# A change to a kernel

A Trainium2 kernel in raw Bass. Each change is traced through the code before it is run; then its result is given, and at the end why.

## The inputs

From the reference program:

~~~python
D_MODEL = 1024
BATCH = 1
SEQ = 512
DEPTH = 1
MEM_LEN = 256
HG_HEADS = 4
HG_KEY_DIM = 128
HG_VAL_DIM = 128
HG_KW = HG_HEADS * HG_KEY_DIM
HG_VW = HG_HEADS * HG_VAL_DIM
HG_CHUNK = 64
ATT_Q_HEADS = 8
ATT_KV_HEADS = 2
ATT_GROUP = ATT_Q_HEADS // ATT_KV_HEADS
ATT_HEAD_DIM = 64
ATT_QW = ATT_Q_HEADS * ATT_HEAD_DIM
ATT_KVW = ATT_KV_HEADS * ATT_HEAD_DIM
WINDOW = 128
ATT_BLOCK = 128
ROPE_THETA = 500000.0
ROT_DIM = ATT_HEAD_DIM // 4
MEM_HEADS = 4
MEM_HEAD_DIM = D_MODEL // MEM_HEADS
D_FF = 2816
CONV_WIDTH = 3
NORM_EPS = 1e-6
IN_SPLITS = (HG_KW, HG_KW, HG_KW, HG_VW, HG_VW, ATT_QW, ATT_KVW, ATT_KVW, D_MODEL, D_MODEL)
IN_COLS = sum(IN_SPLITS)
SPLIT_IDX = [int(c) for c in np.cumsum(IN_SPLITS)[:-1]]
CHUNK = 64
Q_BLOCK = 128
EPS = 1e-6
MLA_HEADS = 8
MLA_NOPE = 64
MLA_ROPE = 32
MLA_V = 64
MLA_Q_RANK = 384
MLA_KV_RANK = 256
ROPE_BASE = 10000.0
MLA_WIDTH = MLA_HEADS * MLA_V
DSA_HEADS = 8
DSA_HEAD_DIM = 64
DSA_WIDTH = DSA_HEADS * DSA_HEAD_DIM
def setup_inputs(seed=0):
    out = dict(first_inputs(seed))
    for name, value in second_inputs(seed + 1).items():
        if name != "x":
            out[name + "_2"] = value
    return out
def setup_inputs(seed=0):
    import zlib
    import numpy as np
    out = dict(_drawn_inputs(seed))
    spreads = {}
    factors = {'norm_mix': 4.625,
     'lower_bounds': 3.299,
     'hg_norm': 6.87,
     'attn_sink': 8.0,
     'norm_mem': 8.0,
     'norm_mem_kv': 8.0,
     'norm_ffn': 3.68,
     'conv_b': 8.0,
     'final_norm': 2.766,
     'norm_g_2': 4.432,
     'g_q_lat_2': 8.0,
     'g_kv_lat_2': 8.0}
    for name, (base, spread) in spreads.items():
        noise = np.random.default_rng([zlib.crc32(name.encode()), seed]).standard_normal(out[name].shape)
        drawn = base * np.exp(spread * noise) if base else spread * noise
        out[name] = __import__('jax').numpy.asarray(drawn.astype(out[name].dtype))
    for name, factor in factors.items():
        out[name] = (out[name] * factor).astype(out[name].dtype)
    return out
~~~

## The kernel

This version passes the check below. Parts that the changes do not touch are left out, as marked.

~~~python
from contextlib import ExitStack
import numpy as np
import concourse.bass as bass
from concourse import mybir
F32, F32R, I32 = mybir.dt.float32, mybir.dt.float32r, mybir.dt.int32
ACT = mybir.ActivationFunctionType
ALU = mybir.AluOpType
AX = mybir.AxisListType
P = 128
S = 512
ST = S // P
D = 1024
DC = D // P
# ... lines 14 to 33 left out
IDX_HEADS = 8
IDX_SCALE = 32 ** -0.5
IDXW_SCALE = IDX_HEADS ** -0.5
TOPK = 128
REL_BUCKETS = 32
REL_MAX = 128
TOEP = 640
BLK = 8
RAW = 4
SPL = 2
# ... lines 44 to 53 left out
STREAM = [
    ("head0", HEAD), ("head1", HEAD), ("head2", HEAD), ("head3", HEAD), ("q_a", [1] * 4),
    ("q_turn", [0] * 2), ("k_a", [1]), ("q_turn2", [0] * 2), ("g_first", [1]), ("v_a", [1, 0]),
    ("k_turn", [0]), ("g_rest", [1] * 3),
# ... lines 58 to 65 stand in the diff
FIRST, ENDS = {}, []
_slots = 0
for _name, _need in STREAM:
    FIRST[_name] = len(ENDS)
# ... lines 70 to 76 stand in the diff
        at[name] = n
        n += count
    return at, n
def q_turn(c):
# ... lines 81 to 83 left out
SPLIT, _ = running([("mix", DC), ("rec", 4), ("att", 4), ("merged", DC), ("memory", DC), ("mem", DC),
                    ("mem_out", DC), ("ffn", DC), ("hidden", FC), ("mix2", DC), ("q_lat", 3),
                    ("c_kv", 2), ("y_a", 4), ("y_b", 4), ("merged2", DC)])
NORMS = ["mix", "memory", "mem", "ffn", "final", "mix2", "q_lat", "c_kv", "out"]
CHUNKS = {n: {"q_lat": 3, "c_kv": 2}.get(n, DC) for n in NORMS}
# ... lines 89 to 95 stand in the diff
ROTATE, _ = running([("first", 5), ("second", 3)])
def band(i):
    return max(0, i - 1), min(ST, i + 2)
def causal(i):
    return 0, i + 1
KINDS = {
    "window": dict(heads=[0, 4, 1, 5, 2, 6, 3, 7], keys=band, per_round=8, banks=1, out="att", group=2),
    "memory": dict(heads=list(range(MEM_HEADS)), keys=lambda i: (0, 2), per_round=4, banks=2, out="mem_out", group=1),
    "mla": dict(heads=list(range(8)), keys=causal, per_round=8, banks=1, out="y_a", group=2),
# ... lines 105 to 142 left out
NORM_LAG = 1
VEC, VEC_COLS = running([
    ("norm_mix", 8), ("norm_mem", 8), ("norm_mem_kv", 8), ("norm_ffn", 8), ("final_norm", 8),
    ("norm_g_2", 8), ("final_g_2", 8), ("g_q_lat_2", 3), ("g_kv_lat_2", 2), ("hg_norm", 4),
# ... lines 147 to 153 stand in the diff
def build(nc, stream, xT, memT, pos, vecs, ident_d, const_r, const_a, const_d, sink_d, relb_d, gvec, x1_d, outT):
    with ExitStack() as ctx:
        def sem(name):
            return ctx.enter_context(nc.semaphore(name))
        top = [1152]
        def aligned(size=512):
            step = 128 if size >= 512 else 32
            return -(-top[0] // step) * step
        def place(name, shape, dt=F32, at=None):
            size = 4 * int(np.prod(shape[1:]))
            off = aligned(size) if at is None else at
            assert off + size <= 229344, (name, off + size)
            if at is None:
                top[0] = off + size
            return nc.alloc_sbuf_tensor_at(name, shape, dt, offset=off)
        hT0 = top[0]
        hT = place("hT", [P, DC, S])
        nH = place("nH", [P, DC, S], F32R)
        nL = place("nL", [P, DC, S], F32R)
        ring = place("ring", [P, RAW, BLK * P])
        wH = place("wH", [P, SPL, BLK * P], F32R)
        wL = place("wL", [P, SPL, BLK * P], F32R)
        ident = place("ident", [P, P])
# ... lines 177 to 218 left out
        top[0] = gla0
# ... lines 220 to 233 left out
        top[0] = OVER
# ... lines 235 to 247 left out
        top[0] = OVER
# ... lines 249 to 259 left out
        top[0] = OVER
        cD = place("cD", [P, COLS_D])
        selm = place("selm", [P, 9 * P])
        wtok = place("wtok", [P, ST, IDX_HEADS])
# ... lines 264 to 271 stand in the diff
        dx = place("dx", [P, 4, S])
        dPT = place("dPT", [P, 2, ST, S])
        d0 = top[0]
        top[0] = late0
        qlat = place("qlat", [P, 3, S])
        ckv = place("ckv", [P, 2, S])
        qlH = place("qlH", [P, 3, S], F32R)
        qlL = place("qlL", [P, 3, S], F32R)
        ckH = place("ckH", [P, 2, S], F32R)
        ckL = place("ckL", [P, 2, S], F32R)
        qi = place("qi", [P, 2, S], at=d0 + 4 * (4 + 2 + 4 + 2 + 4 + 4 + 6) * S)
        assert top[0] <= d0
        top[0] = d0
        qn = place("qn", [P, 4, S])
        qp = place("qp", [P, 2, S])
        kn = place("kn", [P, 4, S])
        kpz = place("kpz", [P, 2, S])
        vA = place("vA", [P, ST, S])
        za = place("za", [P, 4, S])
# ... lines 291 to 297 stand in the diff
        vB = place("vB", [P, ST, S], at=hT0)
        zb = place("zb", [P, 4, S], at=hT0 + 16 * S)
        top[0] = d0
        toep = place("toep", [P, 4, S])
# ... lines 302 to 304 left out
        sgD = place("sgD", [P, 2, S], at=rl0)
# ... lines 306 to 309 left out
        pair = [ctx.enter_context(nc.psum_tensor(f"pair{i}", [P, 2 * S], F32)) for i in range(4)]
        def bank(b):
            return pair[b // 2][:, S * (b % 2):S * (b % 2) + S]
# ... lines 313 to 321 left out
        def c_d(name, a, b):
            return cD[:, AT_D[name] + a:AT_D[name] + b]
        landed = [sem(f"landed{i}") for i in range(RAW)]
        high_done = sem("high_done")
        split_done = sem("split_done")
        multiplied = sem("multiplied")
        freed = [sem("freed0"), sem("freed1")]
        phase = sem("phase")
        ld_vec, ld_a, ld_pos, ld_mem, ld_d, ld_toep, st_gvec, st_out = (
            sem(n) for n in ("ld_vec", "ld_a", "ld_pos", "ld_mem", "ld_d", "ld_toep", "st_gvec", "st_out"))
        ones_set, borders, angle_s, angle_c, tables, lb_diff, lb_exp = (
            sem(n) for n in ("ones_set", "borders", "angle_s", "angle_c", "tables", "lb_diff", "lb_exp"))
        ld_late = [sem(f"ld_late{h}") for h in range(4)]
        ld_x = [sem(f"ld_input{i}") for i in range(DC // 2)]
        half_done = sem("half_done")
        ld_r, st_x1, ld_x1 = sem("ld_r"), sem("st_x1"), sem("ld_x1")
        dve_own = sem("dve_own")
        sq_made, sq_added, sum_done, std_made, r_made = (
            sem(n) for n in ("sq_made", "sq_added", "sum_done", "std_made", "r_made"))
        v_turned = sem("v_turned")
        nt_made, nh_made, nl_made = sem("nt_made"), sem("nh_made"), sem("nl_made")
        sg_made = sem("sg_made")
        x1_made, y_made = sem("x1_made"), sem("y_made")
        rot_done, rot_used, rotated = sem("rot_done"), sem("rot_used"), sem("rotated")
# ... lines 346 to 352 stand in the diff
        conv_made, fsg_made = sem("conv_made"), sem("fsg_made")
        a_sc, a_max, a_neg, a_exp, a_prob, a_turn, a_pt, a_pv = (
            sem("a_" + n) for n in ("sc", "max", "neg", "exp", "prob", "turn", "pt", "pv"))
        t_sc, t_relu, t_acc = sem("t_sc"), sem("t_relu"), sem("t_acc")
        gv_done, gv_out = sem("gv_done"), sem("gv_out")
        gains_made, eps_set, uh_made, ul_made = (sem(n) for n in ("gains_made", "eps_set", "uh_made", "ul_made"))
        def out_of_bank(eng, g):
            eng.wait_ge(freed[g % 2], g // 2 + 1)
        block = ctx.enter_context(nc.Block())
        @block.sync
        def _(sp):
            for c in range(0, DC, 2):
                sp.dma_start(hT[:, c:c + 2, :], xT[:, c:c + 2, :]).then_inc(ld_x[c // 2], 16)
            slots = stream.rearrange("(n r) p m -> n r p m", r=RAW)
            for r in range(RAW):
# ... lines 368 to 377 stand in the diff
            pool.memset(tick[:, :], 0.0).then_inc(ones_set, 1)
            pool.wait_ge(ones_set, 2)
            def split(r, turn_, n, used):
                pool.wait_ge(landed[r], 16 * turn_)
                if used is not None:
                    pool.wait_ge(multiplied, used)
                pool.tensor_tensor(tick[:, 1:2], tick[:, 0:1], tick[:, 0:1], ALU.add).then_inc(high_done, 1)
                pool.tensor_scalar(wH[:, r % SPL, :], ring[:, r, :], 1.0, 0.0, ALU.mult, ALU.add).then_inc(high_done, 1)
                pool.wait_ge(high_done, 2 * n)
                pool.tensor_tensor(wL[:, r % SPL, :], ring[:, r, :], wH[:, r % SPL, :].bitcast(F32),
# ... lines 388 to 396 stand in the diff
            n_slot, n_phase = [0], [0]
            def past_phase():
                n_phase[0] += 1
# ... lines 400 to 403 left out
            def norm_sum(name, width=S):
                pe.wait_ge(sq_added, ADDED[name] + CHUNKS[name] - 1)
                if NORMS.index(name):
                    pe.wait_ge(std_made, NORMS.index(name))
                mm(bank(7)[:, :width], ones[:, :], sums[:, :width], start=True, stop=True).then_inc(sum_done, 1)
            def open_slot():
                r = n_slot[0] % SPL
                n_slot[0] += 1
                pe.wait_ge(split_done, n_slot[0])
# ... lines 413 to 425 left out
            def project(stage, c0, n, xs, width=S, inputs=None):
                for c in range(c0, c0 + n):
                    out = open_bank(FIRST[stage] + c)[:, :width]
                    for k, x in enumerate(xs):
                        if k % BLK == 0:
                            r = open_slot()
                        if inputs == "unscaled" and c == c0:
                            pe.wait_ge(ul_made, k + 1)
                        elif inputs is not None and c == c0:
                            pe.wait_ge(nl_made, SPLIT[inputs] + k + 1)
                        last = three(out, weight(r, k % BLK), x, k == 0, k == len(xs) - 1)
                        if k % BLK == BLK - 1 or k == len(xs) - 1:
                            last.then_inc(multiplied, 1)
            def turn_chunk(stage, raw, at, k, tiles=ST):
                out_of_bank(pe, FIRST[stage] + raw)
                out = open_bank(FIRST[stage] + at)
                for t in range(tiles):
                    cs = slice(P * t, P * t + P)
                    last = nc.tensor.transpose(out[:, cs], vraw[:, k % 2, cs], ident[:, :])
                last.then_inc(v_turned, 1)
# ... lines 446 to 451 left out
            def halves(stage, first, n_slots, k_n, xs, then=None):
                for s in range(n_slots):
                    g = FIRST[stage] + first(s)
                    r = open_slot()
                    for half in range(2):
                        out = open_bank(g + half)
                        for k in range(k_n):
                            last = three(out, weight(r, k_n * half + k), xs[k], k == 0, k == k_n - 1)
                        if half == 0:
                            last.then_inc(half_done, 1)
# ... lines 462 to 468 stand in the diff
                    out = open_bank(at)
# ... lines 470 to 476 stand in the diff
                    project(f"head{h}", j, 1, n_parts, inputs="mix" if h + j == 0 else None)
                else:
                    turn_chunk(f"head{h}", 3, 4, TURNED[f"head{h}"])
# ... lines 480 to 489 left out
            def recurrence(beside):
# ... lines 491 to 493 left out
                def turn_logs(h):
# ... lines 495 to 497 left out
                    for d in range(2):
                        for i in range(ST):
                            cs = slice(P * i, P * i + P)
                            last = nc.tensor.transpose(bank(2 + d)[:, cs], lf[:, d, cs], ident[:, :])
                    last.then_inc(lf_turned, 1)
                def cross_decays(h):
# ... lines 504 to 506 left out
                    for i in range(ST):
                        cs = slice(P * i, P * i + P)
# ... lines 509 to 526 left out
                def tile_scores(h, i):
# ... lines 528 to 531 left out
                    for l in range(LEVELS):
                        cs = slice(P * l, P * l + P)
                        mm(pair[3][:, cs], X[:, n % 2, 1, cs], X[:, n % 2, 0, cs], start=True, stop=True)
                    cs = slice(P * i, P * i + P)
                    if i == 0:
                        pe.wait_ge(k_made, h + 1)
                    mm(pair[3][:, P * LEVELS:], kfb[:, cs], qT[:, h, cs], start=True, stop=True).then_inc(sc_done, 1)
                def cross_scores(h):
# ... lines 540 to 542 left out
                    for j in range(ST):
                        if h and j == ST - 1:
                            pe.wait_ge(o_out, h)
                        out, cs, t = bank(2 + (j + 1) % ST), slice(P * j, P * j + P), j ^ 1
# ... lines 547 to 604 left out
            def attention(name, terms, value, probs, turned, beside=lambda s: None, tail=lambda n: None):
                kind = KINDS[name]
                units, u0, n, group = kind["units"], kind["first"], len(kind["units"]), kind["group"]
# ... lines 608 to 633 left out
                def weigh(js):
# ... lines 635 to 639 left out
                    for bk in range(banks):
                        out = bank(6 + (rnd % 2 if banks == 1 else bk))
                        for n_t, (t, qs) in enumerate(kind["serves"]):
                            for j in js:
                                w, rows = value(kind["heads"][j], t, bk)
# ... lines 645 to 687 left out
            n_parts = parts(nH, nL, DC)
# ... lines 689 to 722 left out
            def window_terms(h, i, keys):
                rows = slice(64 * (h // 4), 64 * (h // 4) + 64)
                return [(qa[rows, h % 4, P * i:P * i + P], ka[rows, keys])]
            def window_value(h, t, bk):
                rows = slice(64 * (h // 4), 64 * (h // 4) + 64)
                return va[:, t, rows], rows
            def rec_beside(s):
                if s == 0:
                    pe.wait_ge(nl_made, SPLIT["rec"] + 4)
# ... lines 732 to 750 left out
            pe.wait_ge(nl_made, SPLIT["memory"] + DC)
# ... lines 752 to 777 left out
            norm_sum("final")
            mm(bank(6), ones[:, :], sums2[:, :], start=True, stop=False)
            mm(bank(6), eps[:, :], sums[:, :], start=False, stop=True).then_inc(sum_done, 1)
            project("q_lat", 1, 2, u_parts)
            project("c_kv", 0, 2, u_parts)
            pe.wait_ge(ld_d, 32)
            rows = slice(0, REL_BUCKETS)
# ... lines 785 to 814 stand in the diff
                if stage == "v_b":
                    values(stage, j)
                else:
                    project(stage, j, 1, n_parts)
            def dsa_beside(s):
                for (stage, j), a, b in dsa_pieces(s):
                    if stage == "v_b":
# ... lines 822 to 831 left out
            def mla_terms(h, i, keys):
                qs = slice(P * i, P * i + P)
                rows = head_rows(h)
# ... lines 835 to 854 left out
        def _(act):
            A = nc.scalar.activation
# ... lines 857 to 869 left out
            def copy_out(stage, c, dst, cols=None, scale=1.0):
                b, free = product(stage, c)
                A(dst, b if cols is None else cols(b), ACT.Copy, scale=scale).then_inc(free, 1)
            def squares(name, x, ready, width=S, chunks=None):
                for c in range(CHUNKS[name]) if chunks is None else chunks:
# ... lines 875 to 881 left out
                    A(sq[:, a % 2, :width] if c else sums[:, :width], x[:, c, :], ACT.Square).then_inc(sq_made, 1)
# ... lines 883 to 888 left out
            def norm(name, x, ready):
                squares(name, x, ready)
                deviation(name)
            def raw_out(stage, at, k, width=S):
                copy_out(stage, at, vraw[:, k % 2, :width], lambda b: b[:, :width])
            def turned_out(stage, at, k, dst, width=S, scale=1.0, few=P):
                act.wait_ge(v_turned, k + 1)
                copy_out(stage, at, dst, lambda b: b[:, :width].rearrange("p (t k) -> p t k", k=P)[:, :, :few], scale)
# ... lines 897 to 909 left out
            def sigmoids(stage, chunks):
                for c in chunks:
                    b, _ = product(stage, c)
                    y = SILU[stage] + c
                    if c >= 2:
                        out_of_bank(act, FIRST[stage] + c - 2)
                    A(sgb[:, y % 2, :], b, ACT.Sigmoid).then_inc(sg_made, 1)
# ... lines 917 to 1038 left out
            def mix_out(stage, k, sg, before=None):
                if k % 4 < 2:
                    c, ring = 2 * (k // 4) + k % 4, sg.shape[1]
# ... lines 1042 to 1136 left out
            for j in range(FC):
# ... lines 1138 to 1140 left out
                A(sgb[:, j % 2, :], cv[:, j % 2, :], ACT.Sigmoid).then_inc(fsg_made, 1)
# ... lines 1142 to 1145 left out
            for c in range(DC):
                out_of_bank(act, FIRST["down"] + c)
                A(uH[:, c, :], hT[:, c, :], ACT.Copy, scale=g12[:, c:c + 1]).then_inc(uh_made, 1)
                for n, total in ((0, sums), (1, sums2)):
# ... lines 1150 to 1155 left out
                    A(sq[:, a % 2, :] if c else total[:, :], hT[:, c, :], ACT.Square,
                      scale=vcol("final_norm", c) if n else 1.0).then_inc(sq_made, 1)
            act.dma_start(cD[:, :], const_d).then_inc(ld_d, 16)
            act.dma_start(relb[:, :], relb_d).then_inc(ld_d, 16)
            act.wait_ge(sum_done, NORMS.index("mix2") + 1)
            A(std[:, :], bank(6), ACT.Sqrt, scale=1.0 / D, bias=EPS * EPS).then_inc(std_made, 1)
            act.wait_ge(r_made, NORMS.index("final") + 1)
            A(std[:, :], bank(7), ACT.Sqrt, scale=1.0 / D, bias=EPS).then_inc(std_made, 1)
# ... lines 1164 to 1198 stand in the diff
                for c in range(2):
                    raw_out("ukv_v", 4 * s + c, TURNED["ukv_v"] + 2 * s + c)
                for c in range(2):
                    h = 2 * s + c
                    turned_out("ukv_v", 4 * s + 2 + c, TURNED["ukv_v"] + h, vA[:, :, P * h:P * h + P])
            barrier()
            act.wait_ge(st_x1, 16)
            act.dma_start(gvec, gv[:, None, :].broadcast_to([8, P, TOEP])).then_inc(st_gvec, 16)
# ... lines 1207 to 1219 left out
            def load_bias(h, done):
                act.dma_start(toep[:, h % 4, :], bass.AP(gvec.tensor, h * P * TOEP + P - 1, [[TOEP - 1, P], [1, S]])).then_inc(done, 16)
# ... lines 1222 to 1233 left out
            act.dma_start(hT[:, :, :], x1_d).then_inc(ld_x1, 16)
            merge("b_mix", sgD, mg2H, "merged2", "a_mix")
            norm("out", hT, residual("out2"))
            for c in range(DC):
                act.wait_ge(y_made, c + 1)
                act.dma_start(outT[:, c, :], hT[:, c, :]).then_inc(st_out, 16)
            act.wait_ge(st_out, 16 * DC)
        @block.vector
        def _(dve):
# ... lines 1243 to 1256 left out
            def open_split(name, c, width=S):
                k = SPLIT[name] + c
                if k >= 2:
                    dve.wait_ge(nl_made, k - 1)
                return nt[:, k % 2, :width]
            def low(name, c, hi, lo, width=S):
                k = SPLIT[name] + c
                dve.wait_ge(nh_made, k + 1)
                V.tensor_tensor(lo[:, c, :], nt[:, k % 2, :width], hi[:, c, :].bitcast(F32),
                                ALU.subtract).then_inc(nl_made, 1)
            def accumulate(name, c, width=S):
# ... lines 1268 to 1271 left out
                V.tensor_tensor(sums[:, :width], sums[:, :width], sq[:, a % 2, :width], ALU.add).then_inc(sq_added, 1)
            def accumulate_all(name, width=S):
                for c in range(1, CHUNKS[name]):
                    accumulate(name, c, width)
            def inverse(name, width=S):
                i = NORMS.index(name)
                dve.wait_ge(std_made, i + 1)
                V.reciprocal(rstd[:, :width], std[:, :width]).then_inc(r_made, 1)
                dve.wait_ge(r_made, i + 1)
# ... lines 1281 to 1283 left out
            def norm(name, x, gain, hi, lo, width=S, beside=lambda c: None):
                chunks = CHUNKS[name]
                for c in range(chunks):
                    beside(c)
                    normed(open_split(name, c, width), x, gain, c, width).then_inc(nt_made, 1)
                    if c:
                        low(name, c - 1, hi, lo, width)
                low(name, chunks - 1, hi, lo, width)
            def silu(stage, chunks, dst, scale=None):
                for c in chunks:
                    dve.wait_ge(sg_made, SILU[stage] + c + 1)
                    b, free = product(stage, c)
                    sg = sgb[:, (SILU[stage] + c) % 2, :]
                    if scale is None:
                        V.tensor_tensor(dst[:, c, :], b, sg, ALU.mult).then_inc(free, 1)
# ... lines 1299 to 1310 stand in the diff
                    out_of_bank(dve, at)
                V.tensor_tensor(x, x, sgb[:, m % 2, :], ALU.add).then_inc(rotated, 1)
            def residual(stage, name, chunks=range(DC), after=lambda c: None):
                for c in chunks:
                    b, free = product(stage, c)
                    V.tensor_tensor(hT[:, c, :], b, hT[:, c, :], ALU.add).then_inc(free, 1)
# ... lines 1317 to 1338 left out
            def recurrence():
# ... lines 1340 to 1344 left out
                def keys(h):
# ... lines 1346 to 1349 left out
                    V.tensor_tensor(kfb[:, :], kk[:, 0, h, :], kk[:, 1, h, :], ALU.add).then_inc(k_made, 1)
# ... lines 1351 to 1361 left out
                def tile(h, i):
                    n, m = UNITS * h + 1 + i, ST * h + i
                    dve.wait_ge(exp_done, n + 1)
                    if m >= 2:
                        dve.wait_ge(sc_done, m - 1)
                    cs = slice(P * i, P * i + P)
                    for l in range(LEVELS):
                        c = 1 << l
                        def two(x):
                            return x.rearrange("p (b two c) -> p two b c", two=2, c=c)
                        ls, xs = slice(HALF * l, HALF * l + HALF), slice(P * l, P * l + P)
                        for kind, half, b, src in ((0, 1, 0, qT[:, h, cs]), (0, 0, 1, qT[:, h, cs]),
                                                   (1, 0, 2, kk[:, 0, h, cs]), (1, 1, 3, kk[:, 1, h, cs])):
                            last = V.tensor_tensor(two(X[:, m % 2, kind, xs])[:, half],
                                                   E[:, n % 2, b, ls].rearrange("p (b c) -> p b c", c=c),
                                                   two(src)[:, half], ALU.mult)
                    last.then_inc(x_made, 1)
# ... lines 1379 to 1447 left out
            def rotary_angles():
# ... lines 1449 to 1452 left out
                for out, shift, lo, hi, done in ((sinA, 0.0, -pi, pi, angle_s),
# ... lines 1454 to 1457 left out
                    src = ang
# ... lines 1459 to 1526 left out
            def mix_pair(stage, p, sg, use):
                for c in (2 * p, 2 * p + 1):
# ... lines 1529 to 1534 left out
                    src, free = bank(g % 2), freed[g % 2]
# ... lines 1536 to 1619 left out
            for j in range(FC):
# ... lines 1621 to 1627 left out
                V.scalar_tensor_tensor(out=y, in0=x[:, 2:S + 2], scalar=w[2], in1=y,
                                       op0=ALU.mult, op1=ALU.add).then_inc(conv_made, 1)
# ... lines 1630 to 1641 left out
            def add_squares(c):
                for n, total in ((0, sums), (1, sums2)):
                    a = ADDED["final"] + 2 * (c - 1) + n
                    dve.wait_ge(sq_made, SQUARE["final"] + 2 * c + n + 1)
                    dve.wait_ge(sq_added, a)
                    V.tensor_tensor(total[:, :], total[:, :], sq[:, a % 2, :], ALU.add).then_inc(sq_added, 1)
            for c in range(DC):
# ... lines 1649 to 1651 left out
                V.tensor_tensor(hT[:, c, :], b, hT[:, c, :], ALU.add).then_inc(free, 1)
# ... lines 1653 to 1656 left out
            dve.wait_ge(std_made, NORMS.index("final") + 1)
            V.reciprocal(sums2[:, :], std[:, :]).then_inc(r_made, 1)
            dve.wait_ge(r_made, NORMS.index("final") + 1)
            def scaled(stage, c, dst):
                b, free = product(stage, c)
                V.tensor_tensor(dst[:, c, :], b, sums2[:, :], ALU.mult).then_inc(free, 1)
            scaled("q_lat", 0, qlat)
            for c in range(DC):
# ... lines 1665 to 1668 left out
                if c in (1, 4):
                    scaled("q_lat", 1 + c // 4, qlat)
            low("mix2", DC - 1, nH, nL)
            for c in range(2):
                scaled("c_kv", c, ckv)
            inverse("mix2")
            for c in range(DC):
# ... lines 1676 to 1726 stand in the diff
            def dsa_gate(stage, j):
                if stage == "z_b":
                    silu(stage, [j], zb)
            def mla_beside(s):
                for x in (2 * s, 2 * s + 1):
                    top_keys(2 + x // 16, x % 16)
# ... lines 1733 to 1754 left out
            for c in range(DC):
                normed(hT[:, c, :], hT, "final_g_2", c).then_inc(y_made, 1)
# ... lines 1757 to 1793 left out
def constants_d():
# ... lines 1795 to 1798 left out
    q, k = np.arange(P)[:, None], np.arange(S)[None, :] - (S - P)
    c["causal"] = np.where((k < 0) | (k // 64 <= q // 64), 0.0, NEG)
    rel = np.arange(TOEP) - (S - 1)
    nb, exact = REL_BUCKETS // 2, REL_BUCKETS // 4
    n = np.abs(rel)
    far = np.log(np.maximum(n, 1).astype(np.float32) / np.float32(exact)) / np.log(REL_MAX / exact) * (nb - exact)
    far = np.minimum(exact + far.astype(np.float32).astype(np.int32), nb - 1)
    bucket = (rel > 0) * nb + np.where(n < exact, n, far)
# ... lines 1807 to 1813 stand in the diff
    k, n = w.shape
    x = w.reshape(k // P, P, n // P, P).transpose(2, 1, 0, 3).reshape(n // P, P, k)
    if pad_to is not None:
        x = np.concatenate([x, np.zeros((n // P, P, pad_to - k), w.dtype)], 2)
    return x
def wide(w):
    return np.concatenate([w, np.zeros((w.shape[0], P - w.shape[1]), w.dtype)], 1)
def weight_stream(a):
# ... lines 1822 to 1840 left out
    q_lat, c_kv, k_rope, z_a, q_b, k_b, v_b, z_b, q_idx, k_idx, w_idx, gate_a2, gate_b2 = np.split(w2, cuts, 1)
    uq = a["w_uq_2"][0].reshape(384, 8, 96)
    uq = np.concatenate([uq[:, :, :64].reshape(384, 512), uq[:, [0, 2, 1, 3, 4, 6, 5, 7], 64:].reshape(384, 256)], 1)
    ukv = a["w_ukv_2"][0].reshape(256, 8, 128)
    ukv_k, ukv_v = ukv[:, :, :64].reshape(256, 512), ukv[:, :, 64:].reshape(256, 512)
    parts = {
        "g_first": blocks(g_r[:, :P]), "g_rest": blocks(g_r[:, P:]),
        "q_a": blocks(q_a), "k_a": blocks(k_a), "v_a": blocks(v_a),
        "rec_mix": mixed(gate_r, a["w_br_rec"][0]), "att_mix": mixed(gate_a, br_att),
        "mix_out": blocks(a["w_mix_out"][0]),
# ... lines 1851 to 1858 stand in the diff
    }
    for h in range(HG_HEADS):
        cs = slice(P * h, P * h + P)
        parts[f"head{h}"] = np.concatenate([blocks(w[:, cs]) for w in (fz_f, fz_b, q_r, i_r)], 0)
    for h in range(MEM_HEADS):
        cs = slice(256 * h, 256 * h + 256)
        parts[f"mem{h}"] = np.concatenate([blocks(w[:, cs]) for w in (mem_k, mem_v, a["w_mem_q"][0])], 0)
# ... lines 1866 to 1882 left out
    return np.concatenate([named[n] for n in VEC], 1)
# ... lines 1884 to 1886 left out
def kernel(**inputs):
# ... lines 1888 to 1901 left out
    x1_d = nc.dram_tensor("x1_d", (P, DC, S), F32).ap()
# ... lines 1903 to 1907 left out
~~~

## The check

Each version is built for the chip and then run in the instruction-level simulator with its race detector on. The run must end, and the outputs must be finite and agree with the reference within bounds. A version can fail by a data race, a semaphore race, a deadlock, NaN or inf, wrong values, a read of memory that it has not written, or a refusal by the build. The simulator fills memory that was never written with NaN and refuses most reads of bytes that still belong to an earlier tile. The race detector takes semaphore waits and drains, with what follows from them, as order. Queue order serves between TensorE's matmuls and transposes, except in the row-tile case below; on another engine it does not order a compute instruction's write after an earlier compute instruction's read, whatever the distance. It also counts as data races, when nothing orders them, two engines on one PSUM bank and 32-partition quadrant, reads included; two matmuls from different row tiles of one tiling mode into one bank and quadrant; and two Pool instructions in which different Q7 cores both read or both write the same 16 partitions, the cores being counted from each operand's start partition. A wait on an engine's compute instruction covers its earlier compute instructions. Most reads of SBUF or PSUM bytes last written under another tensor's name are refused, padding included.

## Change 1, to the kernel above

~~~diff
--- before.py
+++ after.py
@@ -58,8 +58,8 @@
     ("rec_mix", MIX), ("att_mix", MIX), ("mix_out", [1] * DC),
     ("mem0", MEM_HEAD), ("mem1", MEM_HEAD), ("mem2", MEM_HEAD), ("mem3", MEM_HEAD), ("mem_o", [1] * DC),
     ("up", [1] * (2 * FC)), ("down", [3] * DC),
-    ("q_lat", [1] * 3), ("c_kv", [1] * 2), ("q_idx", [1] * 2), ("w_idx", [1]), ("k_idx", [1]), ("w_turn", [0]),
-    ("k_rope", [1]), ("z_a", [1] * 4), ("uq", [1, 0] * 3), ("ukv_k", [1, 0] * 2), ("ukv_v", [1, 0, 0, 0] * 2),
+    ("q_lat", [1] * 3), ("c_kv", [1] * 2), ("q_idx", [1] * 2), ("small", [1]),
+    ("z_a", [1] * 4), ("uq", [1, 0] * 3), ("ukv_k", [1, 0] * 2), ("ukv_v", [1, 0, 0, 0] * 2),
     ("q_b", [1] * 4), ("k_b", [1] * 4), ("v_b", VALUES), ("z_b", [1] * 4),
     ("a_mix", MIX), ("b_mix", MIX), ("out2", [1] * DC),
 ]
@@ -70,7 +70,8 @@
     for _k in _need:
         _slots += _k
         ENDS.append(_slots)
-SLOTS = -(-_slots // RAW) * RAW
+FULL, REST = divmod(_slots, RAW)
+SLOTS = (FULL + (REST > 0)) * RAW
 def running(table):
     at, n = {}, 0
     for name, count in table:
@@ -89,7 +90,7 @@
 SQUARE, _ = running([(n, CHUNKS[n]) for n in NORMS])
 ADDED, _ = running([(n, CHUNKS[n] - 1) for n in NORMS])
 TURNED, _ = running([(f"head{h}", 1) for h in range(HG_HEADS)] + [("v_a", 1)] + [(f"mem{h}", 2) for h in range(MEM_HEADS)]
-                    + [("w_idx", 1), ("ukv_v", 4), ("v_b", 4)])
+                    + [("ukv_v", 4), ("v_b", 4)])
 SILU, _ = running([("q_r", 4), ("g_r", 4), ("z_a", 4), ("z_b", 4)])
 HALF_DONE, _ = running([("rec_mix", DC // 2), ("att_mix", DC // 2), ("uq", 3), ("ukv_k", 2), ("ukv_v", 2),
                         ("a_mix", DC // 2), ("b_mix", DC // 2)])
@@ -147,7 +148,8 @@
     ("conv_w", 3 * FC), ("conv_b", FC), ("lower", 16), ("inv_freq", 1)])
 CONST_R = [("Qf", LQ), ("Qb", LQ), ("Kf", LQ), ("Kb", LQ), ("Pf", P), ("Uf", P), ("Pb", P), ("Ub", P), ("all", P)]
 CONST_A = [("level", 8 * P), ("perm", P), ("band", 3 * P)]
-CONST_D = [("perm", P), ("cos", S), ("sin", S), ("causal", S), ("onehot", TOEP), ("group", 4), ("parity", 2)]
+CONST_D = [("perm", P), ("cos", S), ("sin", S), ("causal", S), ("onehot", TOEP), ("rep_k", P), ("rep_r", P), ("rep_p", P),
+           ("parity", 2)]
 AT_R, COLS_R = running(CONST_R)
 AT_A, COLS_A = running(CONST_A)
 AT_D, COLS_D = running(CONST_D)
@@ -264,8 +266,8 @@
         gv = place("gv", [8, TOEP])
         relb = place("relb", [REL_BUCKETS, 8])
         best = place("best", [P, 8])
-        rl0 = aligned()
-        rl = place("rl", [P, 2, S])
+        rl0 = top[0] = aligned()
+        top[0] += 4 * 2 * S
         late0 = top[0] = aligned()
         yaH = place("yaH", [P, 4, S], F32R)
         yaL = place("yaL", [P, 4, S], F32R)
@@ -291,7 +293,8 @@
         b0 = top[0]
         kp = place("kp", [P, S])
         ki = place("ki", [P, S])
-        kiz = place("kiz", [P, 4, S])
+        rl = place("rl", [P, 2, 2, S])
+        pk = place("pk", [P, S], at=rl0)
         top[0] = b0
         qb = place("qb", [P, 4, S])
         kb = place("kb", [P, 4, S])
@@ -346,7 +349,7 @@
         f_made, lf_made, lf_turned, lh_made, lft_made, zero_one = (
             sem(n) for n in ("f_made", "lf_made", "lf_turned", "lh_made", "lft_made", "zero_one"))
         dec_done, exp_done, x_made, k_made = (sem(n) for n in ("dec_done", "exp_done", "x_made", "k_made"))
-        kiz_made, kpz_made = sem("kiz_made"), sem("kpz_made")
+        rep_done, rep_out, kpz_made = sem("rep_done"), sem("rep_out"), sem("kpz_made")
         sc_done, masked, s_made = sem("sc_done"), sem("masked"), sem("s_made")
         cross_done, cross_out, o_done, o_out = (sem(n) for n in ("cross_done", "cross_out", "o_done", "o_out"))
         o_sq, o_sum, o_std, o_norm = (sem(n) for n in ("o_sq", "o_sum", "o_std", "o_norm"))
@@ -368,10 +371,13 @@
                 if r == 1:
                     sp.wait_ge(ld_x[-1], 16)
                 sp.dma_start(ring[:, r, :], slots[0, r]).then_inc(landed[r], 16)
-            with sp.Fori(0, SLOTS // RAW - 1) as n:
+            with sp.Fori(0, FULL - 1) as n:
                 for r in range(RAW):
                     sp.wait_ge(split_done, RAW * n + r + 1)
                     sp.dma_start(ring[:, r, :], slots[n + 1, r]).then_inc(landed[r], 16)
+            for r in range(REST):
+                sp.wait_ge(split_done, RAW * (FULL - 1) + r + 1)
+                sp.dma_start(ring[:, r, :], slots[FULL, r]).then_inc(landed[r], 16)
         @block.gpsimd
         def _(pool):
             pool.memset(ones[:, :], 1.0).then_inc(ones_set, 1)
@@ -388,9 +394,11 @@
                                    ALU.subtract).then_inc(split_done, 1)
             for r in range(RAW):
                 split(r, 1, r + 1, r - SPL + 1 if r >= SPL else None)
-            with pool.Fori(1, SLOTS // RAW) as n:
+            with pool.Fori(1, FULL) as n:
                 for r in range(RAW):
                     split(r, n + 1, RAW * n + r + 1, RAW * n + r - SPL + 1)
+            for r in range(REST):
+                split(r, FULL + 1, RAW * FULL + r + 1, RAW * FULL + r - SPL + 1)
         @block.tensor
         def _(pe):
             mm = nc.tensor.matmul
@@ -462,7 +470,7 @@
                     last.then_inc(multiplied, 1)
                     if then is not None:
                         then(s)
-            def rotate(name, n, src, raw, perm, at=None):
+            def rotate(name, n, src, raw, perm, at=None, to=None):
                 m = ROTATE[name] + n
                 out_of_bank(pe, raw)
                 if at is not None:
@@ -470,7 +478,7 @@
                 else:
                     if n >= 2:
                         pe.wait_ge(rot_used, n - 1)
-                    out = bank(4 + m % 2)
+                    out = bank(4 + m % 2 if to is None else to)
                 mm(out, perm, src, start=True, stop=True).then_inc(rot_done, 1)
             def head_step(h, j):
                 if j < 4:
@@ -785,30 +793,43 @@
             mm(bank(4)[0:8, :], relb[:, :], c_d("onehot", 0, S)[rows, :], start=True, stop=True)
             mm(bank(5)[0:8, :TOEP - S], relb[:, :], c_d("onehot", S, TOEP)[rows, :], start=True, stop=True).then_inc(gv_done, 1)
             project("q_idx", 0, 2, n_parts, inputs="mix2")
-            project("w_idx", 0, 1, n_parts)
-            project("k_idx", 0, 1, n_parts)
-            turn_chunk("w_idx", 0, FIRST["w_turn"] - FIRST["w_idx"], TURNED["w_idx"])
-            project("k_rope", 0, 1, n_parts)
+            project("small", 0, 1, n_parts)
             project("z_a", 0, 1, n_parts)
+            out_of_bank(pe, FIRST["small"])
+            pe.wait_ge(gv_out, 2)
+            pe.wait_ge(std_made, NORMS.index("final") + 1)
+            for i in range(ST):
+                cs = slice(P * i, P * i + P)
+                last = nc.tensor.transpose(bank(4)[:, cs], pk[:, cs], ident[:, :])
+            last.then_inc(rep_done, 1)
+            mm(bank(2), c_d("rep_k", 0, P), pk[:, :], start=True, stop=True).then_inc(rep_done, 1)
+            mm(bank(3), c_d("rep_r", 0, P), pk[:, :], start=True, stop=True).then_inc(rep_done, 1)
+            rotate("second", 0, pk[:, :], FIRST["small"], c_d("rep_p", 0, P), to=6)
+            def index_scores(n):
+                i, h4 = n // 2 + 1, n % 2
+                w = P * (i + 1)
+                if n:
+                    pe.wait_ge(t_relu, 2 * n)
+                else:
+                    pe.wait_ge(rep_out, 3)
+                for g in range(4):
+                    rows = slice(32 * g, 32 * g + 32)
+                    last = mm(bank(2 + g)[:, :w], qi[rows, h4, P * i:P * i + P], ki[rows, :w], start=True, stop=True)
+                last.then_inc(t_sc, 1)
             norm_sum("q_lat")
             project("z_a", 1, 1, n_parts)
+            index_scores(0)
             norm_sum("c_kv")
-            pe.wait_ge(kiz_made, 4)
             project("z_a", 2, 1, n_parts)
-            for n in range(3 * IDX_HEADS):
-                i, h = n // IDX_HEADS + 1, n % IDX_HEADS
-                if n == 2:
-                    project("z_a", 3, 1, n_parts)
-                if n >= 2:
-                    pe.wait_ge(t_relu, n - 1)
-                mm(bank(2 + n % 2)[:, :P * (i + 1)], qi[:, h // 4, P * i:P * i + P], kiz[:, h % 4, :P * (i + 1)],
-                   start=True, stop=True).then_inc(t_sc, 1)
-            pe.wait_ge(t_relu, 3 * IDX_HEADS)
-            rotate("second", 0, kp[:, :], FIRST["k_rope"], c_d("perm", 0, P))
+            index_scores(1)
+            project("z_a", 3, 1, n_parts)
+            index_scores(2)
             ql, ck = parts(qlH, qlL, 3), parts(ckH, ckL, 2)
+            pe.wait_ge(nl_made, SPLIT["q_lat"] + 3)
+            halves("uq", lambda s: 2 * s, 3, 3, ql, lambda s: index_scores(3 + s))
             pe.wait_ge(nl_made, SPLIT["c_kv"] + 2)
-            halves("uq", lambda s: 2 * s, 3, 3, ql)
             halves("ukv_k", lambda s: 2 * s, 2, 2, ck)
+            pe.wait_ge(t_relu, 12)
             for c in range(2):
                 rotate("second", 1 + c, qp[:, c, :], FIRST["uq"] + 4 + c, c_d("perm", 0, P))
             def dsa_product(stage, j):
@@ -1164,35 +1185,44 @@
             highs("mix2", nH, DC)
             for c in range(2):
                 copy_out("q_idx", c, qi[:, c, :])
-            raw_out("w_idx", 0, TURNED["w_idx"])
-            copy_out("k_idx", 0, ki[:, :])
-            turned_out("w_turn", 0, TURNED["w_idx"], wtok[:, :, :], scale=IDXW_SCALE, few=IDX_HEADS)
-            act.wait_ge(x1_made, DC)
-            act.dma_start(x1_d, hT[:, :, :]).then_inc(st_x1, 16)
             act.wait_ge(gv_done, 1)
             A(gv[:, :S], bank(4)[0:8, :], ACT.Copy).then_inc(gv_out, 1)
             A(gv[:, S:], bank(5)[0:8, :TOEP - S], ACT.Copy).then_inc(gv_out, 1)
             act.wait_ge(gv_out, 2)
             squares("q_lat", qlat, lambda c: out_of_bank(act, FIRST["q_lat"] + c))
-            copy_out("k_rope", 0, kp[:, :])
+            copy_out("small", 0, pk[:, :])
             sigmoids("z_a", [0])
+            act.wait_ge(rep_done, 1)
+            A(wtok[:, :, :], bank(4).rearrange("p (t k) -> p t k", k=P)[:, :, 64:64 + IDX_HEADS], ACT.Copy,
+              scale=IDXW_SCALE).then_inc(rep_out, 1)
+            for n, (b, dst) in enumerate(((2, ki), (3, kp))):
+                act.wait_ge(rep_done, 2 + n)
+                A(dst[:, :], bank(b), ACT.Copy).then_inc(rep_out, 1)
+            def index_relu(n):
+                w = P * (n // 2 + 2)
+                act.wait_ge(t_sc, n + 1)
+                for m in (2 * n, 2 * n + 1):
+                    if m >= 2:
+                        act.wait_ge(t_acc, 2 * (m - 1))
+                    A(rl[:, m % 2, :, :w], pair[1 + m % 2][:, :].rearrange("p (b t) -> p b t", b=2)[:, :, :w],
+                      ACT.Relu, scale=IDX_SCALE).then_inc(t_relu, 1)
             deviation("q_lat")
+            sigmoids("z_a", [1])
             squares("c_kv", ckv, lambda c: out_of_bank(act, FIRST["c_kv"] + c))
+            index_relu(0)
             highs("q_lat", qlH, 3)
-            sigmoids("z_a", [1])
+            act.wait_ge(x1_made, DC)
+            act.dma_start(x1_d, hT[:, :, :]).then_inc(st_x1, 16)
             deviation("c_kv")
+            sigmoids("z_a", [2])
+            index_relu(1)
             highs("c_kv", ckH, 2)
-            sigmoids("z_a", [2])
-            for n in range(3 * IDX_HEADS):
-                if n == 2:
-                    sigmoids("z_a", [3])
-                w = P * (n // IDX_HEADS + 2)
-                act.wait_ge(t_sc, n + 1)
-                if n >= 2:
-                    act.wait_ge(t_acc, n - 1)
-                A(rl[:, n % 2, :w], bank(2 + n % 2)[:, :w], ACT.Relu, scale=IDX_SCALE).then_inc(t_relu, 1)
-            for c in range(6):
-                copy_out("uq", c, qn[:, c, :] if c < 4 else qp[:, c - 4, :])
+            sigmoids("z_a", [3])
+            index_relu(2)
+            for s in range(3):
+                for c in (2 * s, 2 * s + 1):
+                    copy_out("uq", c, qn[:, c, :] if c < 4 else qp[:, c - 4, :])
+                index_relu(3 + s)
             for c in range(4):
                 copy_out("ukv_k", c, kn[:, c, :])
             for s in range(2):
@@ -1299,12 +1329,12 @@
                     else:
                         V.scalar_tensor_tensor(out=dst[:, c, :], in0=b, scalar=scale, in1=sg,
                                                op0=ALU.mult, op1=ALU.mult).then_inc(free, 1)
-            def rotate(name, n, x, cos, sin, at=None):
+            def rotate(name, n, x, cos, sin, at=None, to=None):
                 m = ROTATE[name] + n
                 dve.wait_ge(rot_done, m + 1)
                 if m:
                     dve.wait_ge(rotated, m)
-                partners, read = (bank(4 + m % 2), rot_used) if at is None else (bank(at % 2), freed[at % 2])
+                partners, read = (bank(4 + m % 2 if to is None else to), rot_used) if at is None else (bank(at % 2), freed[at % 2])
                 V.tensor_tensor(sgb[:, m % 2, :], partners, sin, ALU.mult).then_inc(read, 1)
                 own(V.tensor_tensor(x, x, cos, ALU.mult))
                 if at is not None:
@@ -1676,51 +1706,56 @@
                 V.scalar_tensor_tensor(out=hT[:, c, :], in0=hT[:, c, :], scalar=vcol("final_norm", c), in1=rstd[:, :],
                                        op0=ALU.mult, op1=ALU.mult).then_inc(x1_made, 1)
             dve.wait_ge(ld_d, 32)
-            out_of_bank(dve, FIRST["k_idx"])
-            for g in range(4):
-                V.tensor_scalar(kiz[:, g, :], ki[:, :], c_d("group", g, g + 1), None, ALU.mult).then_inc(kiz_made, 1)
             accumulate_all("q_lat")
             silu("z_a", [0], za)
             inverse("q_lat")
-            accumulate_all("c_kv")
             norm("q_lat", qlat, "g_q_lat_2", qlH, qlL)
             silu("z_a", [1], za)
-            inverse("c_kv")
-            norm("c_kv", ckv, "g_kv_lat_2", ckH, ckL)
-            out_of_bank(dve, FIRST["w_turn"])
+            accumulate_all("c_kv")
             at = {1: 0, 2: 2 * P, 3: 5 * P}
-            silu("z_a", [2], za)
-            for n in range(3 * IDX_HEADS):
-                if n == 2:
-                    silu("z_a", [3], za)
-                i, h = n // IDX_HEADS + 1, n % IDX_HEADS
-                w = P * (i + 1)
-                acc = selm[:, at[i]:at[i] + w]
-                dve.wait_ge(t_relu, n + 1)
-                if h:
-                    dve.wait_ge(t_acc, n)
-                V.scalar_tensor_tensor(out=acc, in0=rl[:, n % 2, :w], scalar=wtok[:, i, h:h + 1],
-                                       in1=acc if h else c_d("causal", S - w, S),
-                                       op0=ALU.mult, op1=ALU.add).then_inc(t_acc, 1)
-            dve.wait_ge(t_acc, 3 * IDX_HEADS)
             def top_keys(i, rnd):
                 acc = selm[:, at[i]:at[i] + P * (i + 1)]
                 own(V.max(best[:, :], acc))
                 own(V.match_replace(acc, best[:, :], acc, TAKEN))
                 if rnd == TOPK // 8 - 1:
                     own(V.tensor_scalar(acc, acc, 0.9 * TAKEN, NEG, ALU.is_gt, ALU.mult))
+            def index_sum(n):
+                i, h4 = n // 2 + 1, n % 2
+                w = P * (i + 1)
+                acc = selm[:, at[i]:at[i] + w]
+                for k in range(4):
+                    h, done = 4 * h4 + k, 4 * n + k
+                    dve.wait_ge(t_relu, 2 * n + k // 2 + 1)
+                    if h:
+                        dve.wait_ge(t_acc, done)
+                    V.scalar_tensor_tensor(out=acc, in0=rl[:, k // 2, k % 2, :w], scalar=wtok[:, i, h:h + 1],
+                                           in1=acc if h else c_d("causal", S - w, S),
+                                           op0=ALU.mult, op1=ALU.add).then_inc(t_acc, 1)
+            dve.wait_ge(rep_out, 1)
+            index_sum(0)
+            inverse("c_kv")
+            silu("z_a", [2], za)
+            index_sum(1)
+            norm("c_kv", ckv, "g_kv_lat_2", ckH, ckL)
+            silu("z_a", [3], za)
+            index_sum(2)
+            dve.wait_ge(t_acc, 8)
+            for n in (3, 4, 5):
+                for r in range(3 * n - 9, 3 * n - 6):
+                    top_keys(1, r)
+                index_sum(n)
             for c in (2, 3):
                 out_of_bank(dve, FIRST["z_a"] + c)
-            rotate("second", 0, kp[:, :], c_d("cos", 0, S), c_d("sin", 0, S))
+            dve.wait_ge(rep_out, 3)
+            rotate("second", 0, kp[:, :], c_d("cos", 0, S), c_d("sin", 0, S), to=6)
             dve.wait_ge(rotated, ROTATE["second"] + 1)
             for g in range(2):
                 V.tensor_scalar(kpz[:, g, :], kp[:, :], c_d("parity", g, g + 1), None, ALU.mult).then_inc(kpz_made, 1)
-            for r in range(TOPK // 8 // 2):
-                top_keys(1, r)
             for c in range(2):
                 rotate("second", 1 + c, qp[:, c, :], c_d("cos", 0, S), c_d("sin", 0, S))
-            for r in range(TOPK // 8 // 2, TOPK // 8):
+            for r in range(9, TOPK // 8):
                 top_keys(1, r)
+            dve.wait_ge(t_acc, 3 * IDX_HEADS)
             barrier()
             def causal_mask(i):
                 return c_d("causal", S - P * (i + 1), S)
@@ -1807,7 +1842,9 @@
     onehot = np.zeros((P, TOEP), np.float32)
     onehot[bucket, np.arange(TOEP)] = 1.0
     c["onehot"] = onehot
-    c["group"] = np.arange(P)[:, None] // 32 == np.arange(4)[None, :]
+    c["rep_k"] = np.arange(P)[:, None] == np.arange(P)[None, :] % 32
+    c["rep_r"] = np.arange(P)[:, None] == 32 + np.arange(P)[None, :] % 32
+    c["rep_p"] = np.roll(c["perm"] * (np.arange(P)[:, None] < 32), 32, 0)[:, np.arange(P) % 32]
     c["parity"] = np.arange(P)[:, None] // 32 % 2 == np.arange(2)[None, :]
     return np.concatenate([np.asarray(c[n], np.float32) for n, _ in CONST_D], 1)
 def blocks(w, pad_to=None):
@@ -1851,8 +1888,8 @@
         "mem_o": blocks(a["w_mem_o"][0]),
         "up": np.stack([gate, up], 1).reshape(-1, P, SLOT),
         "down": blocks(a["w_down"][0], 3 * SLOT).reshape(DC, P, 3, SLOT).transpose(0, 2, 1, 3).reshape(-1, P, SLOT),
-        "q_idx": blocks(q_idx), "k_idx": blocks(np.tile(k_idx, (1, 4))), "w_idx": blocks(wide(w_idx)),
-        "q_lat": blocks(q_lat), "c_kv": blocks(c_kv), "k_rope": blocks(np.tile(k_rope, (1, 4))),
+        "q_idx": blocks(q_idx), "small": blocks(wide(np.concatenate([k_idx, k_rope, w_idx], 1))),
+        "q_lat": blocks(q_lat), "c_kv": blocks(c_kv),
         "uq": per_slot(blocks(uq), 2), "ukv_k": per_slot(blocks(ukv_k), 2), "ukv_v": per_slot(blocks(ukv_v), 2),
         "z_a": blocks(z_a), "q_b": blocks(q_b), "k_b": blocks(k_b), "v_b": blocks(v_b), "z_b": blocks(z_b),
         "a_mix": mixed(gate_a2, a["w_o_a_2"][0]), "b_mix": mixed(gate_b2, a["w_o_b_2"][0]), "out2": blocks(a["w_out_2"][0]),
~~~

### Trace

1. Hunks in order.
- STREAM: w_idx, k_idx, w_turn and k_rope become one "small" slot.
- SLOTS: split into FULL and REST.
- TURNED: loses w_idx.
- CONST_D: group (4) becomes rep_k, rep_r, rep_p (384).
- Placement: rl moves to kiz's place as [P,2,2,S]; pk goes at rl0.
- Semaphores: rep_done and rep_out replace kiz_made.
- sync and Pool: tail loops.
- PE: rotate gains `to`; replication, row-tiled scores in banks 2-5, rotation in bank 6.
- ACT: pk, wtok, ki, kp, paired relu, later x1 store.
- DVE: index_sum, interleaved top_keys.
- Host: constants and the packed weight.

2. Stream tail. `sp.Fori(0, FULL - 1)` ends at n=FULL-2 and loads block FULL-1. The tail loads block FULL, slot r, after split_done RAW*(FULL-1)+r+1, the split of the same ring slot one turn before. Pool's loop ends at n=FULL-1. Its tail waits landed[r] for 16*(FULL+1) and multiplied RAW*FULL+r-1, which frees wH/wL[r%2]. With REST=0 both tails are empty. The DRAM shape still divides by RAW. Closed.

3. Space. cD grows 380 columns, 1520 bytes. pk uses 2048 of the 4096 bytes at rl0. kp+ki+rl is 1+1+4 units of S, equal to the old 1+1+4, so qi at unit 26 still starts where rl ends (20+6). The total depends on OVER, which is left out. Growth is small.

4. Packed weights. k_idx (32), k_rope (32) and w_idx (8) give 72 columns, padded by wide to 128, so pk rows are 0-31, 32-63, 64-71 and zeros. rep_k has ones at k = m%32, giving ki four copies. rep_r picks 32+m%32, giving kp four copies. rep_p rolls perm's first 32 rows down to 32-63 and repeats its columns mod 32, which is perm applied to the tiled kp if partners stay within 32. perm's definition is left out; it served a tiled k_rope before. Columns 64:72 of each transposed tile are w_idx per token. Closed.

5. Are banks 2-6 free when PE replicates? Bank 4 and 5 held gv; `pe.wait_ge(gv_out, 2)` covers both ACT reads. Bank 6 was read by the first Sqrt, std_made 5; NORMS.index("final")+1 = 5 matches. pk is written by `copy_out("small", ...)`, and `out_of_bank(pe, FIRST["small"])` waits for its increment. cD is covered by PE's ld_d 32. The transposes give rep_done 1, then 2 and 3 come from banks 2 and 3; ACT waits 1, 2, 3 in that order.

6. index_scores(0) waits rep_out 3: wtok has left bank 4, ki bank 2, kp bank 3, and ki is written. Bank 5 was covered by gv_out. The four matmuls use rows 0, 32, 64, 96 and banks 2, 3, 4, 5. Do different row tiles meet in one bank? Each g keeps its own bank on every n, and between calls t_relu 2n is required. The Trainium skill's tensor page states that matmuls end in program order, so t_sc on the last is enough. Operands both start at partition 32g, which is a legal tile row. Head 4*h4+g matches the former h//4, h%4.

7. Relu counts. n=0: m=0,1 read pair[1], pair[2] with no t_acc wait. n=1: m=2 waits t_acc 2, m=3 waits 4. n=5: m=10 waits 18, m=11 waits 20. rl[m%2] was last read by two sums of m-2, ending at 2(m-1). DVE for k=0..3 waits t_relu 2n+1, 2n+1, 2n+2, 2n+2 and reads rl[k//2, k%2]. Accumulator chaining waits t_acc 4n+k when h is nonzero. Last: n=5, k=3 waits 23, makes 24. Each semaphore has one incrementing engine. Closed.

8. Can the queues lock? Number q_lat 0-2, c_kv 3-4, q_idx 5-6, small 7, z_a 8-11, uq 12-17. PE z_a0 needs 6 free, an ACT copy that comes early. ACT reaches small after gv and q_lat squares. norm_sum("q_lat") needs DVE's accumulations, issued before its silu. ACT's deviation and z_a1 sigmoid follow; index_relu(0) needs only PE's z_a1 and scores 0. Then highs("q_lat") feeds DVE's norm. DVE silu z_a1 and accumulate c_kv release norm_sum("c_kv"). ACT deviation c_kv, sigmoid z_a2, index_relu(1) needs t_acc 4 from index_sum(0), which DVE reaches without c_kv's deviation. DVE inverse, silu 2, index_sum(1), norm meets ACT's highs c_kv. index_relu(2) needs t_acc 8, present before that norm.

9. Later trips. PE uq s=0 needs 10 and 11 free, silu z_a 2 and 3; `then(s)` issues scores 3 after t_relu 6. ACT copies uq 0 and 1, then relu 3 needs t_acc 12, from index_sum(2). Relu 4 needs 16 from index_sum(3), behind top_keys rounds 0-2 only. No cycle.

10. top_keys(1) begins after t_acc 8, which is n=0 and n=1, all eight heads of i=1. Rounds 0-2, 3-5, 6-8, then 9-15 make 16; the threshold runs at 15. index_sum(3..5) writes other selm columns. t_acc 24 is waited before the barrier.

11. Rotation 0 has m=5. DVE reads bank 6 after rot_done 6 and kp after rep_out 3. sgb[1] was read by silu z_a3, whose freed increment DVE waits for. Rotations 1 and 2 use banks 4 and 5 after t_relu 12; rot_used 1 is also met. No rewrite of bank 6 is printed before the barrier.

12. rstd rewrite in inverse("c_kv"): norm q_lat's last low waits nh_made, which follows every nt_made, so its reads are ordered. Does the x1 store, now later, race with hT's reuse as vB and zb? ACT waits x1_made DC, and st_x1 16 after the barrier, before its own later writes and before z_b sigmoids that gate zb. Closed on printed lines.

13. TURNED: ukv_v moves from 14 to 13 for both engines. Both raws of s=0 come after mem3's turns, and v_turned k+1 stays consistent. Bank parities shift by three slots, and the printed users take g%2; other uses are left out.

14. Forecast: no fault found. The riskiest new access is the row-tiled scores into banks 4 and 5, closed by gv_out 2, rep_out 3 and t_relu 2n. What remains is unseen placement and parity. A pass is expected.

Verdict before the run: it passes the check (chance of passing: 79 in 100).

### Result

The version passed the check. It also gave the right result on a Trainium2 chip.

## Why change 1 passed

A near version deadlocked:

~~~text
DeadlockException: Deadlock detected!
simulate(): machine quiescent with 7 timeline(s) still parked — deadlock:
  The program has branches, so an instruction said to be still to come may never run.
  Core 0: PL is stuck at I-293 (TensorTensor, kernel.py:386): multiplied (Sem106) is 225 and must be >= 226. Everything found on this core that adds to it has run; PE I-7785 (Matmult, kernel.py:423) is the last in program order.
  Core 0: PE is stuck at I-12808 (EventSemaphore, just after kernel.py:410): barrier_Pool_Activation_PE_DVE_SP_release (Sem97) is 0 and must be >= 1. PL I-12815 (EventSemaphore) would add 4, but comes 9 instructions after I-293, where PL is stuck.
[cut]
~~~

From that version to this one:

~~~diff
--- before.py
+++ after.py
@@ -71,5 +71,6 @@
         _slots += _k
         ENDS.append(_slots)
-SLOTS = -(-_slots // RAW) * RAW
+FULL, REST = divmod(_slots, RAW)
+SLOTS = (FULL + (REST > 0)) * RAW
 def running(table):
     at, n = {}, 0
@@ -371,8 +372,11 @@
                     sp.wait_ge(ld_x[-1], 16)
                 sp.dma_start(ring[:, r, :], slots[0, r]).then_inc(landed[r], 16)
-            with sp.Fori(0, SLOTS // RAW - 1) as n:
+            with sp.Fori(0, FULL - 1) as n:
                 for r in range(RAW):
                     sp.wait_ge(split_done, RAW * n + r + 1)
                     sp.dma_start(ring[:, r, :], slots[n + 1, r]).then_inc(landed[r], 16)
+            for r in range(REST):
+                sp.wait_ge(split_done, RAW * (FULL - 1) + r + 1)
+                sp.dma_start(ring[:, r, :], slots[FULL, r]).then_inc(landed[r], 16)
         @block.gpsimd
         def _(pool):
@@ -391,7 +395,9 @@
             for r in range(RAW):
                 split(r, 1, r + 1, r - SPL + 1 if r >= SPL else None)
-            with pool.Fori(1, SLOTS // RAW) as n:
+            with pool.Fori(1, FULL) as n:
                 for r in range(RAW):
                     split(r, n + 1, RAW * n + r + 1, RAW * n + r - SPL + 1)
+            for r in range(REST):
+                split(r, FULL + 1, RAW * FULL + r + 1, RAW * FULL + r - SPL + 1)
         @block.tensor
         def _(pe):
~~~

The easiest break is the tail of the weight stream. The message and code give 225 real slots: PE's last Matmult leaves `multiplied` at 225, and each slot adds one. Before the change there were 227, because w_idx, k_idx and k_rope took three slots where "small" takes one.

The near version rounds up to 228. Slot s, counted from 0, waits for `multiplied` s-1, so padded slots 225 and 226 need 224 and 225, but slot 227 needs 226, which nothing produces. That is Pool's stuck TensorTensor; PE then waits at the barrier for Pool. With 227 real slots the same padding asked for 226 of 227 and ran.

Here `FULL, REST = divmod(_slots, RAW)` gives 56 and 1. `pool.Fori(1, FULL)` ends at slot 223, needing 222. `for r in range(REST):` adds only slot 224, needing 223, with `landed[0]` at 16*57. The sync tail loads it after `split_done` 221. Both queues stop at the last real slot. The rule, that a wait must not exceed what the consumer ever adds, comes from the code and the message.

The trace in hindsight. The forecast was right. Step 2 decided it, partly: it derived the tail's waits correctly, but kept them symbolic, never compared them with PE's total of 225, and did not see that padding by three would hang.

Step 13 uses the wrong unit in "Bank parities shift by three slots": weight slots fall by two (227 to 225); the positions in `ENDS`, which choose the banks, do fall by three.

Step 5 asks about banks 2-6 but says nothing of who used 2 and 3 earlier. Steps 3, 4, 12 and 13 rest on left-out lines: total space, `perm`, later hT writers and other bank users. The pass settles these for the simulator, and the chip run gave the right result.

To carry over. When a change alters how many items a ring carries, count the items and test the last padded trip's wait against the consumer's final total. Padding harmless at one remainder can hang at another.
